# A change to a kernel

A Trainium2 kernel in Tile for eight cores. Each change is traced through the code before it is run; then its result is given, and at the end why.

## The reference

~~~python
import jax, jax.numpy as jnp
from jax import lax
import numpy as np
D_MODEL = 1024
BATCH = 1
SEQ = 1024
DEPTH = 2
N_MIXERS = 2
N_LAYERS_A = (DEPTH + N_MIXERS - 1) // N_MIXERS
N_LAYERS_B = DEPTH // N_MIXERS
LRU_WIDTH = D_MODEL
LRU_HEADS = 4
LRU_HEAD_DIM = LRU_WIDTH // LRU_HEADS
CONV_WIDTH = 4
LRU_C = 8.0
MIN_RAD = 0.9
MAX_RAD = 0.999
POOL_WINDOWS = (2, 4, 8, 16)
POOL_GROUPS = len(POOL_WINDOWS)
POOL_GROUP_DIM = D_MODEL // POOL_GROUPS
D_FF = 4 * D_MODEL
N_MOD = 6
EPS = 1e-6
kernel_name = "hybrid_rglru_multiscale_pool_adaln"
def rms_norm(x, g):
    xf = x.astype(jnp.float32)
    y = xf * lax.rsqrt(jnp.mean(xf * xf, axis=-1, keepdims=True) + EPS)
    return (y * g.astype(jnp.float32)).astype(x.dtype)
def modulate(h, shift, scale):
    return h * (1.0 + scale[:, None, :]) + shift[:, None, :]
def causal_depthwise_conv(x, w, b):
    s = x.shape[1]
    xp = jnp.pad(x, ((0, 0), (CONV_WIDTH - 1, 0), (0, 0)))
    y = xp[:, 0:s] * w[0]
    for k in range(1, CONV_WIDTH):
        y = y + xp[:, k:k + s] * w[k]
    return y + b
def _lru_combine(left, right):
    a1, b1 = left
    a2, b2 = right
    return a1 * a2, a2 * b1 + b2
def block_diag_linear(x, w, b):
    bsz, s, _ = x.shape
    xh = x.reshape(bsz, s, LRU_HEADS, LRU_HEAD_DIM)
    y = jnp.einsum("bshi,hij->bshj", xh, w) + b
    return y.reshape(bsz, s, LRU_WIDTH)
def rg_lru(x, w_a, b_a, w_x, b_x, lam):
    gate_r = jax.nn.sigmoid(block_diag_linear(x, w_a, b_a)).astype(jnp.float32)
    gate_i = jax.nn.sigmoid(block_diag_linear(x, w_x, b_x)).astype(jnp.float32)
    log_a = LRU_C * gate_r * jax.nn.log_sigmoid(lam.astype(jnp.float32))
    a = jnp.exp(log_a)
    mult = jnp.sqrt(-jnp.expm1(2.0 * log_a))
    u = mult * (gate_i * x.astype(jnp.float32))
    _, h = lax.associative_scan(_lru_combine, (a, u), axis=1)
    return h.astype(x.dtype)
def recurrent_mixer(h, w_y, b_y, w_in, b_in, conv_w, conv_b, w_a, b_a, w_x, b_x, lam, w_out, b_out):
    gate_branch = jax.nn.gelu(jnp.einsum("bsd,dw->bsw", h, w_y) + b_y)
    xr = jnp.einsum("bsd,dw->bsw", h, w_in) + b_in
    xr = causal_depthwise_conv(xr, conv_w, conv_b)
    xr = rg_lru(xr, w_a, b_a, w_x, b_x, lam)
    return jnp.einsum("bsw,wd->bsd", xr * gate_branch, w_out) + b_out
def pool_mixer(h, w_pool, pool_scale):
    bsz, s, _ = h.shape
    hf = h.astype(jnp.float32)
    counts = jnp.arange(1, s + 1, dtype=jnp.float32)
    outs = []
    for g, win in enumerate(POOL_WINDOWS):
        xg = hf[..., g * POOL_GROUP_DIM:(g + 1) * POOL_GROUP_DIM]
        cs = jnp.cumsum(xg, axis=1)
        cs_lag = jnp.pad(cs, ((0, 0), (win, 0), (0, 0)))[:, :s]
        mean = (cs - cs_lag) / jnp.minimum(counts, float(win))[None, :, None]
        outs.append(mean - xg)
    pooled = jnp.stack(outs, axis=2).astype(h.dtype)
    mixed = jnp.einsum("bsgi,gij->bsgj", pooled, w_pool).reshape(bsz, s, D_MODEL)
    return mixed * pool_scale
def sq_relu_mlp(h, w1, w2):
    u = jax.nn.relu(jnp.einsum("bsd,df->bsf", h, w1))
    return jnp.einsum("bsf,fd->bsd", u * u, w2)
def setup_float32(seed: int = 0) -> dict:
    key = jax.random.key(0)
    ks = jax.random.split(key, 26)
    f32 = jnp.float32
    nrm = lambda k, shape, s: (jax.random.normal(k, shape, f32) * s)
    d, w, hd, na, nb = D_MODEL, LRU_WIDTH, LRU_HEAD_DIM, N_LAYERS_A, N_LAYERS_B
    rad = jnp.sqrt(jax.random.uniform(ks[15], (na, w), f32, MIN_RAD ** 2, MAX_RAD ** 2))
    return {
        "x": nrm(ks[0], (BATCH, SEQ, d), 1.0),
        "c": nrm(ks[1], (BATCH, d), 1.0),
        "w_mod": nrm(ks[2], (DEPTH, d, N_MOD * d), 0.5 * d ** -0.5),
        "b_mod": nrm(ks[3], (DEPTH, N_MOD * d), 0.02),
        "norm_mix_g": 1.0 + nrm(ks[4], (DEPTH, d), 0.05),
        "norm_ffn_g": 1.0 + nrm(ks[5], (DEPTH, d), 0.05),
        "lru_w_y": nrm(ks[6], (na, d, w), d ** -0.5),
        "lru_b_y": nrm(ks[7], (na, w), 0.02),
        "lru_w_in": nrm(ks[8], (na, d, w), d ** -0.5),
        "lru_b_in": nrm(ks[9], (na, w), 0.02),
        "lru_conv_w": nrm(ks[10], (na, CONV_WIDTH, w), CONV_WIDTH ** -0.5),
        "lru_conv_b": nrm(ks[11], (na, w), 0.02),
        "lru_w_a": nrm(ks[12], (na, LRU_HEADS, hd, hd), hd ** -0.5),
        "lru_b_a": nrm(ks[13], (na, LRU_HEADS, hd), 0.02),
        "lru_w_x": nrm(ks[14], (na, LRU_HEADS, hd, hd), hd ** -0.5),
        "lru_b_x": nrm(ks[16], (na, LRU_HEADS, hd), 0.02),
        "lru_lambda": jnp.log(rad) - jnp.log1p(-rad),
        "lru_w_out": nrm(ks[17], (na, w, d), w ** -0.5),
        "lru_b_out": nrm(ks[18], (na, d), 0.02),
        "pool_w": nrm(ks[19], (nb, POOL_GROUPS, POOL_GROUP_DIM, POOL_GROUP_DIM), POOL_GROUP_DIM ** -0.5),
        "pool_scale": 1.0 + nrm(ks[20], (nb, d), 0.1),
        "ffn_w1": nrm(ks[21], (DEPTH, d, D_FF), d ** -0.5),
        "ffn_w2": nrm(ks[22], (DEPTH, D_FF, d), D_FF ** -0.5),
        "final_norm_g": 1.0 + nrm(ks[23], (d,), 0.05),
    }
def reference_float32(x, c, w_mod, b_mod, norm_mix_g, norm_ffn_g, lru_w_y, lru_b_y, lru_w_in, lru_b_in,
              lru_conv_w, lru_conv_b, lru_w_a, lru_b_a, lru_w_x, lru_b_x, lru_lambda, lru_w_out,
              lru_b_out, pool_w, pool_scale, ffn_w1, ffn_w2, final_norm_g):
    cond = jax.nn.silu(c)
    for i in range(DEPTH):
        mod = jnp.einsum("bd,de->be", cond, w_mod[i]) + b_mod[i]
        sh_m, sc_m, gt_m, sh_f, sc_f, gt_f = jnp.split(mod, N_MOD, axis=-1)
        h = modulate(rms_norm(x, norm_mix_g[i]), sh_m, sc_m)
        j = i // N_MIXERS
        if i % N_MIXERS == 0:
            y = recurrent_mixer(h, lru_w_y[j], lru_b_y[j], lru_w_in[j], lru_b_in[j],
                                lru_conv_w[j], lru_conv_b[j], lru_w_a[j], lru_b_a[j],
                                lru_w_x[j], lru_b_x[j], lru_lambda[j], lru_w_out[j], lru_b_out[j])
        else:
            y = pool_mixer(h, pool_w[j], pool_scale[j])
        x = x + gt_m[:, None, :] * y
        h = modulate(rms_norm(x, norm_ffn_g[i]), sh_f, sc_f)
        x = x + gt_f[:, None, :] * sq_relu_mlp(h, ffn_w1[i], ffn_w2[i])
    return rms_norm(x, final_norm_g)
_drawn_inputs = setup_float32
def setup_float32(seed=0):
    import zlib
    import numpy as np
    out = dict(_drawn_inputs(seed))
    spreads = {}
    factors = {'norm_mix_g': 3.223,
     'lru_b_y': 8.0,
     'lru_b_in': 5.359,
     'lru_conv_b': 5.288,
     'lru_b_a': 8.0,
     'lru_b_x': 8.0,
     'lru_b_out': 8.0,
     'norm_ffn_g': 3.31,
     'pool_scale': 3.232}
    for name, (base, spread) in spreads.items():
        noise = np.random.default_rng([zlib.crc32(name.encode()), seed]).standard_normal(out[name].shape)
        drawn = base * np.exp(spread * noise) if base else spread * noise
        out[name] = __import__('jax').numpy.asarray(drawn.astype(out[name].dtype))
    for name, factor in factors.items():
        out[name] = (out[name] * factor).astype(out[name].dtype)
    return out
def setup_inputs():
    return {k: jnp.asarray(v).astype(jnp.bfloat16) for k, v in setup_float32(0).items()}
def reference(**inputs):
    out = reference_float32(**{k: v.astype(jnp.float32) for k, v in inputs.items()})
    return jax.tree.map(lambda v: v.astype(jnp.bfloat16), out)
~~~

## The kernel

This version passes the check below. Parts that the changes do not touch are left out, as marked.

~~~python
import numpy as np
import ml_dtypes
from concourse import mybir
import concourse.bass as bass
from concourse.libnrt import get_dma_mask_from_physical, logical_to_physical_core_id, PhysicalAddress
F32 = mybir.dt.float32
BF = mybir.dt.bfloat16
ALU = mybir.AluOpType
ACT = mybir.ActivationFunctionType
EPS = 1e-6
WINS = (2, 4, 8, 16)
def input_shard_spec():
    h = "hbm"
    return {
        "lru_w_y": (None, None, h), "lru_w_in": (None, None, h),
        "lru_b_y": (None, h), "lru_b_in": (None, h),
        "lru_conv_w": (None, None, h), "lru_conv_b": (None, h),
        "lru_w_a": (None, h, None, None), "lru_w_x": (None, h, None, None),
        "lru_b_a": (None, h, None), "lru_b_x": (None, h, None),
        "lru_lambda": (None, h), "lru_w_out": (None, h, None),
        "ffn_w1": (None, None, h), "ffn_w2": (None, h, None),
    }
# ... lines 23 to 48 left out
def kernel(tc, ins, outs):
    nc = tc.nc
    out = outs[0]
    POOL = mybir.EngineType.Pool
    EO = {POOL, mybir.EngineType.PE, mybir.EngineType.Activation, mybir.EngineType.DVE}
# ... lines 54 to 57 left out
    pid = nc.sync.partition_id()
# ... lines 59 to 61 left out
    with es:
# ... lines 63 to 68 left out
        V, S, G, PE = nc.vector, nc.scalar, nc.gpsimd, nc.tensor
        def mm(name="mm"):
            return pp.tile([128, 512], F32, name=name, tag="mm")
        def sm(name="sm"):
            return ps.tile([128, 512], F32, name=name, tag="sm")
        def T(shape, dt, name, tag=None):
            return cp.tile(shape, dt, name=name, tag=tag or name)
        SYNC = mybir.DependencyInfo(mybir.DependencyClass.Sync, mybir.DependencyReason.DATA)
        issued = []
        pace = [4]
        def load(dst, src):
            i = nc.sync.dma_start(out=dst, in_=src)
            if len(issued) >= pace[0]:
                tc.add_manual_dep(i.ins, issued[-pace[0]], SYNC, reason="load pacing")
            issued.append(i.ins.name)
            return i
        def after(i, depth):
            issued.extend([i.ins.name] * depth)
            pace[0] = depth
        def load_split(dst, src, n):
            k = dst.shape[1] // n
            for i in range(n):
                load(dst[:, i * k:(i + 1) * k], src[:, i * k:(i + 1) * k])
        rows1 = T([8, 256], F32, "rows1")
        rows2 = T([32, 128], F32, "rows2")
# ... lines 94 to 96 left out
        idf = T([128, 128], F32, "idf")
        G.memset(idf[:], 0.0)
        G.affine_select(out=idf[:], in_=idf[:], compare_op=ALU.not_equal, fill=1.0, base=0,
                        pattern=[[-1, 128]], channel_multiplier=1)
# ... lines 101 to 104 left out
        def table(func):
            S.activation(dum[:], dum[:], func)
        lamr = T([4, 128], BF, "lamr")
        S.dma_start(out=lamr[:], in_=ins["lru_lambda"].rearrange("l (t p) -> (l t) p", p=128))
# ... lines 109 to 121 left out
        G.dma_start(out=bm1[:], in_=ins["b_mod"][0:1, bass.ds(gpid * 256, 256)])
        for i in range(2):
            G.dma_start(out=xt[i], in_=ins["x"][0, bass.ds(gbase + i * 128, 128), :])
        G.dma_start(out=xh[:], in_=ins["x"][0, bass.ds((gbase + 1020) % 1024, 4), :])
        cst = T([128, 32], F32, "cst")
        nc.sync.dma_start(out=cst[:], in_=cst_d[bass.ds(pid, 1), :, :].rearrange("r p c -> (r p) c"))
        prmA = T([24, 128], BF, "prmA")
        prmB = T([44, 128], BF, "prmB")
        def rows_load(tile, srcs):
            a = 0
            for n, src in srcs:
                G.dma_start(out=tile[a:a + n, :], in_=src)
                a += n
# ... lines 135 to 141 left out
        def load_w1(l, hfs=(0, 1), ks=range(8)):
            if hfs[0] == 0:
                w1[l] = wp.tile([128, 8, 2048], BF, name=f"w1_{l}", tag="wff")
            v = ins["ffn_w1"][l].rearrange("(k p) f -> p k f", p=128)
            for hf in hfs:
                for i in ks:
                    load(w1[l][:, i, hf * 1024:(hf + 1) * 1024], v[:, i, hf * 1024:(hf + 1) * 1024])
        def load_w2(l, lo, hi):
            if lo == 0:
                w2[l] = wp.tile([128, 16, 1024], BF, name=f"w2_{l}", tag="wff")
            v = ins["ffn_w2"][l].rearrange("(k p) f -> p k f", p=128)
            for i in range(lo, hi):
                load(w2[l][:, i:i + 1], v[:, i:i + 1])
        idb = T([128, 128], BF, "idb")
        V.tensor_copy(idb[:], idf[:])
        wps0 = [None]
        def warm(n):
            w_ = sm("warm")
            for i in range(n):
                PE.matmul(w_[:, 0:128], lhsT=ones[:], rhs=ones[:], start=True, stop=True)
        with tc.collective(replica_groups=[list(range(8))],
# ... lines 163 to 218 left out
            wmm = wp.tile([128, 8, 1280], BF, name="wmm", tag="wff")
# ... lines 220 to 229 left out
            inc = cc.remote_dma_broadcast_einops(rows1[:], mrow[:], remote_sem=sems[0], repeat="R p f -> S (R p) f")
            cc.wait_inc(sems[0], inc, acquire=[rows1[:]])
            rows_load(prmB, (
                (4, ins["lru_b_a"].rearrange("l h (t p) -> (l h t) p", p=128)),
# ... lines 234 to 244 left out
            def halo_tr():
                for d in range(8):
                    PE.transpose(hxb[:, d, :], xh[:, d * 128:(d + 1) * 128], idb[0:4, 0:4])
            def halo_st():
                for d in range(8):
                    PE.matmul(hsp[:, 0:4], lhsT=ones[:], rhs=hsq[:, d, :], start=d == 0, stop=d == 7)
# ... lines 251 to 256 left out
            def rt_tr(i):
                for d in range(8):
                    rtb = rts[d // 4][:].bitcast(BF).rearrange("p (a c) -> p a c", a=4)
                    PE.transpose(rtb[:, d % 4, i * 128:(i + 1) * 128], xt[i][:, d * 128:(d + 1) * 128], idb[:])
# ... lines 261 to 281 left out
            def ht_tr(i):
                for d in (0, 4, 1, 5, 2, 6, 3, 7):
                    PE.transpose(htb[d // 4][:, d % 4, i * 128:(i + 1) * 128], xn[i][:, d * 128:(d + 1) * 128], idb[:])
# ... lines 285 to 293 left out
            def diag(q):
                V.tensor_scalar(dg[:, q, :], idb[:], PA[:, 4 + q:5 + q], None, ALU.mult)
# ... lines 296 to 310 left out
            PA = T([128, 24], F32, "PA")
# ... lines 312 to 317 left out
            for fp in range(2):
# ... lines 319 to 330 left out
                if fp == 0:
                    ppb = sm("ppb")
                    PE.transpose(ppb[:].bitcast(BF)[:, 0:44], prmB[:], idb[0:44, 0:44])
                    PB = T([128, 44], F32, "PB")
# ... lines 335 to 342 left out
            def wy_mm(f):
                p_ = mm("yg")
                for k in range(8):
                    PE.matmul(p_[:, 0:256], lhsT=wy[:, k, f * 128:(f + 1) * 128], rhs=hT[:, k, 4:260], start=k == 0, stop=k == 7)
                ygp.append(p_)
            xc = T([128, 4, 256], BF, "xc")
            def conv(f):
                p_ = mm("cv") if f < 2 else sm("cv2")
                for k in range(4):
                    PE.matmul(p_[:, 0:256], lhsT=dg[:, k * 4 + f, :], rhs=xr[:, f, 1 + k:257 + k], start=k == 0, stop=k == 3)
                V.tensor_scalar(xc[:, f, :], p_[:, 0:256], PA[:, 20 + f:21 + f], None, ALU.add)
# ... lines 354 to 360 left out
            def gate(f):
                hh, jt = f // 2, f % 2
                p_ = mm("gate")
                for g, w in enumerate((wa, wx)):
                    for it in range(2):
                        PE.matmul(p_[:, g * 256:g * 256 + 256], lhsT=w[:, 2 * hh + it, jt * 128:(jt + 1) * 128],
                                  rhs=xc[:, 2 * hh + it, :], start=it == 0, stop=it == 1)
                S.activation(thr[:, f, :], p_[:, 0:256], ACT.Tanh, bias=bah[:, f:f + 1], scale=0.5, accum_out=thsum[:, f:f + 1])
                S.activation(thi[:, f, :], p_[:, 256:512], ACT.Tanh, bias=bah[:, 4 + f:5 + f], scale=0.5)
            def gate_v(f):
                V.tensor_scalar(thr[:, f, :], thr[:, f, :], 1.0, k2[:, f:f + 1], ALU.add, ALU.mult)
                V.scalar_tensor_tensor(out=uu[:, f, :], in0=thi[:, f, :], scalar=1.0, in1=xc[:, f, :], op0=ALU.add, op1=ALU.mult)
            def head(hh):
                hs_ = slice(2 * hh, 2 * hh + 2)
                S.activation(tl[:, hs_, :], thr[:, hs_, :], ACT.Tanh, scale=-0.5)
                S.activation(av[:, hs_, :], thr[:, hs_, :], ACT.Exp)
            def head_u(hh):
                hs_ = slice(2 * hh, 2 * hh + 2)
                V.scalar_tensor_tensor(out=uu[:, hs_, :], in0=av[:, hs_, :], scalar=1.0, in1=uu[:, hs_, :], op0=ALU.add, op1=ALU.mult)
# ... lines 380 to 398 left out
            P_ = T([128, 4, 256], BF, "P_", tag="xn1")
            def prods(f):
                V.tensor_tensor_scan(P_[:, f, :], av[:, f, :], zcol[:].broadcast_to([128, 256]), 1.0, ALU.mult, ALU.add)
# ... lines 402 to 405 left out
            def mod_mm(q0, n):
                mp = sm("mp")
                for q in range(n):
                    for k in range(8):
                        PE.matmul(mp[:, q:q + 1], lhsT=wmm[:, k, (q0 + q) * 128:(q0 + q + 1) * 128], rhs=condT[:, k:k + 1], start=k == 0, stop=k == 7)
                return mp
            def mod_rows(q0, n, bias, rows, sem, mp):
                if q0 == 0:
                    ms = T([128, n], F32, f"ms{q0}")
# ... lines 415 to 422 left out
                inc = cc.remote_dma_broadcast_einops(rows[:], mr[:], remote_sem=sem, repeat="R q p -> S (R q) p")
                cc.wait_inc(sem, inc, acquire=[rows[:]])
            for hh in range(2):
                S.activation(tl[:, 2 * hh:2 * hh + 2, :], tl[:, 2 * hh:2 * hh + 2, :], ACT.Sqrt)
            mod_rows(0, 4, bm2, rows2, sems[2], mod_mm(0, 4))
            warm(46)
            G.tensor_tensor(uu[:, 1, :], uu[:, 1, :], tl[:, 1, :], ALU.mult)
            G.tensor_tensor(uu[:, 3, :], uu[:, 3, :], tl[:, 3, :], ALU.mult)
            V.tensor_tensor(uu[:, 0, :], uu[:, 0, :], tl[:, 0, :], ALU.mult)
            G.tensor_tensor(uu[:, 2, :], uu[:, 2, :], tl[:, 2, :], ALU.mult)
            for f in (0, 1, 3, 2):
                V.tensor_tensor_scan(tl[:, f, :], av[:, f, :], uu[:, f, :], 0.0, ALU.mult, ALU.add)
            V.tensor_copy(snd[:, 4:8].unsqueeze(2), tl[:, :, 255:256])
            prods(2)
            pt = sm("pt")
            PE.transpose(pt[0:8, 0:128], snd[:], idf[:])
            prow = T([8, 128], F32, "prow")
            gl = T([128, 4, 256], BF, "gl", tag="gl")
            for f in range(4):
                S.activation(gl[:, f, :], ygp[f][:, 0:256], ACT.Gelu_apprx_tanh, bias=PB[:, 8 + f:9 + f])
            prow_i = V.tensor_copy(prow[:], pt[0:8, 0:128])
            prods(3)
            V.tensor_tensor(tl[:, 0, :], tl[:, 0, :], gl[:, 0, :], ALU.mult)
            G.tensor_tensor(P_[:, 0, :], P_[:, 0, :], gl[:, 0, :], ALU.mult)
            G.tensor_tensor(tl[:, 1, :], tl[:, 1, :], gl[:, 1, :], ALU.mult)
            after(prow_i, 4)
            for i in range(4):
                load(wmm[:, 2 * i:2 * i + 2, 512:1280], wmv[1, :, 2 * i:2 * i + 2, bass.ds(pid * 768, 768)])
            load_w1(0, (1,), range(2))
            inc = cc.remote_dma_broadcast_einops(pfx[:], prow[:], remote_sem=sems[1], repeat="R q p -> S (R q) p")
            cc.wait_inc(sems[1], inc, acquire=[pfx[:]])
            for f in range(1, 4):
                G.tensor_tensor(P_[:, f, :], P_[:, f, :], gl[:, f, :], ALU.mult)
            table(ACT.Sqrt)
            qr_f = T([128, 8, 256], BF, "qr_f", tag="xtt")
            qr_l = T([128, 2, 1024], BF, "qr_l", tag="wm1")
            zh = T([16, 1024], BF, "zh")
            ev = T([128, 8, 1024], BF, "ev", tag="ev")
            mp2 = sm("mp2")
            PE.transpose(mp2[:, 0:32], rows2[:], idf[0:32, 0:32])
            warm(20)
            for i in range(4):
                G.memset(ev[:, 2 * i:2 * i + 2, :].bitcast(F32), 0.0)
            G.memset(qr_l[:].bitcast(F32), 0.0)
            pb = sm("pb")
            PE.transpose(pb[:, 0:64], pfx[:], idf[0:64, 0:64])
            warm(14)
            pbv = pb[:, 0:64].rearrange("p (r q) -> p q r", q=8)
            Am = T([128, 4, 8], F32, "Am")
            Em = T([128, 4, 8], F32, "Em")
            def cb(a, b):
                return cst[:, a:b].unsqueeze(1).broadcast_to([128, 4, 8])
            V.tensor_tensor(Am[:], pbv[:, 0:4, :], cb(0, 8), ALU.mult)
            V.tensor_tensor(Am[:], Am[:], cb(8, 16), ALU.add)
            V.tensor_tensor(Em[:], pbv[:, 4:8, :], cb(16, 24), ALU.mult)
            hin = T([128, 4, 8], F32, "hin")
            V.tensor_tensor_scan(hin[:].rearrange("p q r -> p (q r)"), Am[:].rearrange("p q r -> p (q r)"),
                                 Em[:].rearrange("p q r -> p (q r)"), 0.0, ALU.mult, ALU.add)
            yv = T([128, 4, 256], BF, "yv", tag="xn0")
            def yvf(f):
                V.scalar_tensor_tensor(out=yv[:, f, :], in0=P_[:, f, :], scalar=hin[:, f, 7:8], in1=tl[:, f, :], op0=ALU.mult, op1=ALU.add)
            for f in range(4):
                if f > 1:
                    V.tensor_tensor(tl[:, f, :], tl[:, f, :], gl[:, f, :], ALU.mult)
                yvf(f)
            mt2 = T([128, 32], F32, "mt2")
            V.tensor_copy(mt2[:], mp2[:, 0:32])
            gtm0, shf0, scf0, gtf0 = (mt2[:, 8 * i:8 * i + 8] for i in range(4))
            Af = [T([128, 8], F32, f"Af{l}") for l in range(2)]
            shb = [T([128, 8], BF, f"shb{l}") for l in range(2)]
            def ffn_mod(l, sc, sh):
                V.scalar_tensor_tensor(out=Af[l][:], in0=sc, scalar=1.0, in1=PB[:, 12 + 8 * l:20 + 8 * l], op0=ALU.add, op1=ALU.mult)
                V.tensor_copy(shb[l][:], sh)
            ffn_mod(0, scf0, shf0)
            gbo = T([128, 8], F32, "gbo")
            V.scalar_tensor_tensor(out=gbo[:], in0=gtm0, scalar=0.5, in1=PB[:, 28:36], op0=ALU.mult, op1=ALU.mult)
            gth = T([128, 8], F32, "gth")
            V.tensor_scalar(gth[:], gtm0, 0.5, None, ALU.mult)
            loc = [sems[7]]
            def sibling(arm, dst, src, sem):
                peer = int(arm) ^ 1
                pa = PhysicalAddress.from_phys(peer)
                mask = get_dma_mask_from_physical(int(arm), peer)
                cc.remote_dma(dst, src, remote_sem=sem, local_sem=loc[0], pid=pa.pnc, routing_id=pa.rid, dma_engine_mask=mask)
            def pair_send(dst, src, sem):
                for arm in tc.SwitchCoreId([POOL], n=128):
                    sibling(arm, dst, src, sem)
                cc.wait_inc(sem, 16, acquire=[dst])
            xA = T([128, 8, 258], BF, "xA", tag="thr")
            sqb = T([128, 8, 256], BF, "sqb", tag="thi")
# ... lines 513 to 515 left out
            def wop(d):
                o = (d % 4) // 2 * 256
                return wps[2 * (d // 4) + d % 2][:, o:o + 256]
# ... lines 519 to 524 left out
            def qmd(d):
                src = wop(d)
                if d % 2 == 0 or d == 7:
                    return S.activation(qm[:, d, :], src, ACT.Identity, scale=gth[:, d:d + 1], bias=gbo[:, d:d + 1])
                else:
                    return V.tensor_scalar(qm[:, d, :], src, gth[:, d:d + 1], gbo[:, d:d + 1], ALU.mult, ALU.add)
            for i in range(4):
                qmd(2 * i)
                qlast = qmd(2 * i + 1)
                pair_send(qr_m[i][:], qm[:, 2 * i:2 * i + 2, :], sems[3 + i])
            cc.wait_inc(sems[7], 64, acquire_for_writing=[qm[:]])
            for d in (4, 6):
                G.tensor_tensor(x1[:, d:d + 2, :], xTb[:, d:d + 2, :], qm[:, d:d + 2, :], ALU.add)
# ... lines 538 to 542 left out
            def norm_x(d, l):
                S.activation(xA[:, d, 0:256], x1[:, d, :], ACT.Copy, scale=Af[l][:, d:d + 1])
            def norm_sq(d, c=0, eng="GGGGVVSS"):
                if eng[d] == "G":
                    G.tensor_tensor(sqb[:, d, c:256], x1[:, d, c:256], x1[:, d, c:256], ALU.mult)
                elif eng[d] == "V":
                    V.tensor_tensor(sqb[:, d, c:256], x1[:, d, c:256], x1[:, d, c:256], ALU.mult)
                else:
                    S.activation(sqb[:, d, c:256], x1[:, d, c:256], ACT.Square)
# ... lines 552 to 554 left out
            def ffn_up(l, extra=None):
                s_ = rot.tile([128, 256], F32, name="s_", tag="s_", bufs=1)
                NG = 5
                grp = [mm("up") for _ in range(NG)]
                stp = sm("stp")
                def stat(k):
                    PE.matmul(stp[:, 0:256], lhsT=ones[:], rhs=sqb[:, k, :], start=k == 0, stop=k == 1)
# ... lines 562 to 565 left out
                def second():
                    while pend:
                        f, t_ = pend.pop()
                        if f % 2:
                            S.activation(t_[:], t_[:], ACT.Relu)
                            S.activation(us[:, f, :], t_[:], ACT.Square)
                        else:
                            V.scalar_tensor_tensor(out=us[:, f, :], in0=t_[:], scalar=0.0, in1=t_[:], op0=ALU.max, op1=ALU.mult)
                def evac(f, p_):
                    S.copy(cv[l][:, f:f + 1], p_[:, 256:257])
                    t_ = rot.tile([128, 256], BF, name="t_", tag="t_", bufs=3)
                    V.scalar_tensor_tensor(out=t_[:], in0=s_[:], scalar=cv[l][:, f:f + 1], in1=p_[:, 0:256], op0=ALU.mult, op1=ALU.add)
                    second()
                    pend.append((f, t_))
                for k in range(8):
                    for f in range(NG):
                        PE.matmul(grp[f][:, 0:257], lhsT=w1[l][:, k, f * 128:(f + 1) * 128], rhs=xA[:, k, 0:257], start=k == 0, stop=k == 7)
                    if k == 7 - l:
                        stat(0)
                        stat(1)
                mse = rot.tile([128, 256], F32, name="mse", tag="mse", bufs=1)
                mses[0] = mse
                V.tensor_scalar(mse[:], stp[:, 0:256], 1.0 / 1024, EPS, ALU.mult, ALU.add)
                S.activation(s_[:], mse[:], ACT.Sqrt)
                for f in range(NG):
                    evac(f, grp[f])
                for f in range(NG, 16):
                    p_ = mm("up2")
                    for k in range(8):
                        PE.matmul(p_[:, 0:257], lhsT=w1[l][:, k, f * 128:(f + 1) * 128], rhs=xA[:, k, 0:257], start=k == 0, stop=k == 7)
                    evac(f, p_)
                    if extra is not None:
                        extra(f)
                second()
                return mse
        gbc = T([128, 1024], BF, "gbc", tag="xh")
        bandG = T([128, 4, 256], BF, "bandG", tag="xn1")
        bandA = T([128, 4, 256], BF, "bandA", tag="xn2")
        bfx = T([128, 4, 32], BF, "bfx")
        wpl = T([128, 8, 256], BF, "wpl")
        after(qlast, 4)
        load_w1(0, (1,), range(2, 8))
        load_w2(0, 0, 16)
        with tc.collective(replica_groups=[list(range(8))], shared_outs=[rows3[:], qr_f[:], qr_l[:], zh[:], ev[:]], sems=24) as cc1:
            cc = cc1
            sf, sz, sl_, sg = list(cc.sems[0:5]), cc.sems[5], list(cc.sems[6:10]) + [cc.sems[19]], list(cc.sems[10:18])
            lf, lz, lq, lg = cc.sems[20:24]
            loc[0] = lf
            for d in range(8):
# ... lines 615 to 618 left out
            load(gbc[:], ins["final_norm_g"][:].partition_broadcast(128))
            load(bandG[:], band_d[:, :, :])
            load(bfx[:], first_d[bass.ds(pid, 1), :, :, :].rearrange("r p g c -> (r p) g c"))
            load(wpl[:], ins["pool_w"][0].rearrange("g (i p) j -> p (g i) j", p=128))
            pace[0] = 3
            load_w1(1)
            for d in range(8):
                norm_sq(d, eng="GGVSVVSS")
            mt3 = T([128, 48], F32, "mt3")
            shm1, scm1, gtm1, shf1, scf1, gtf1 = (mt3[:, 8 * i:8 * i + 8] for i in range(6))
            A1 = T([128, 8], F32, "A1")
            gs1 = T([128, 8], F32, "gs1")
            wpA = wpl
            g_hi = T([48, 128], BF, "g_hi", tag="prmB")
            g_lo = T([48, 128], BF, "g_lo", tag="prmA")
            def layer1_mod(f):
                if f == 6:
                    mod_rows(4, 6, bm3, rows3, cc.sems[18], mp1)
                if f != 13:
                    return
                mp3 = sm("mp3")
                PE.transpose(mp3[:, 0:48], rows3[:], idf[0:48, 0:48])
                V.tensor_copy(mt3[:], mp3[:, 0:48])
# ... lines 642 to 649 left out
            r2 = rot.tile([128, 256], F32, name="r2", tag="jk", bufs=1)
# ... lines 651 to 654 left out
            def arrive(ds):
                for d in ds:
                    V.tensor_tensor(xb2[:, d, :], x1[:, d, :], qr_f[:, d, :], ALU.add)
                    S.activation(sqb[:, d, :], xb2[:, d, :], ACT.Square)
            def arrive2(ds):
                for d in ds:
                    V.tensor_tensor(x2[:, d, :], x1[:, d, :], qr_f[:, d, :], ALU.add)
            pieces = ((0, 1), (2, 3), (4, 5), (6,), (7,))
            for i, ds in enumerate(pieces):
# ... lines 664 to 677 left out
                if i:
                    if i < 4:
                        arrive(pieces[i - 1])
                    if i < 3:
                        arrive2(pieces[i - 1])
            cc.wait_inc(lf, 16 * len(pieces), acquire_for_writing=[qf[:]])
            sst = sm("sst")
            gps = []
            zps = [[mm("z") for _ in range(2)] for _ in range(2)]
            def zmm(g):
                for tt in range(2):
                    for i in range(2):
                        PE.matmul(zps[tt][g // 2][:, (g % 2) * 256:(g % 2) * 256 + 256], lhsT=xb2[:, 2 * g + i, tt * 128:(tt + 1) * 128],
                                  rhs=wpA[:, 2 * g + i, :], start=i == 0, stop=i == 1)
            zs = [T([128, 1024], BF, f"zs{tt}", tag=("xr", "xc")[tt]) for tt in range(2)]
            zmm(0)
            zmm(1)
            S.copy(zs[0][:, 0:512], zps[0][0][:])
            V.tensor_copy(zs[1][:, 0:512], zps[1][0][:])
            zmm(2)
            def sstm(ds):
                for d in ds:
                    for tt in range(2):
                        PE.matmul(sst[:, tt:tt + 1], lhsT=sqb[:, d, tt * 128:(tt + 1) * 128], rhs=ones[:, 0:1],
                                  start=d == 0 and tt == 0, stop=d == 7, skip_group_check=True)
            sstm(range(6))
            arrive((6,))
            gtb = T([128, 1024], F32, "gtb", tag="tl")
            for half in range(2):
                gp = mm("gp")
                for t in range(4):
                    R = 40 + 4 * half + t
                    for i, part in enumerate((g_hi, g_lo)):
                        PE.matmul(gp[:, t * 128:(t + 1) * 128], lhsT=idb[0:48, R:R + 1].broadcast_to([48, 128]), rhs=part[:], start=i == 0, stop=i == 1)
                gps.append(gp)
            arrive((7,))
            V.tensor_copy(zs[1][:, 512:768], zps[1][1][:, 0:256])
            S.copy(zs[0][:, 512:768], zps[0][1][:, 0:256])
            for d in range(4, 8):
                G.tensor_tensor(x2[:, d, :], x1[:, d, :], qr_f[:, d, :], ALU.add)
            sstm((6, 7))
            zmm(3)
            rst = T([128, 2], F32, "rst")
            V.tensor_scalar(rst[:], sst[:, 0:2], 1.0 / 1024, EPS, ALU.mult, ALU.add)
            S.activation(rst[:], rst[:], ACT.Sqrt)
            V.reciprocal(rst[:], rst[:])
            V.tensor_scalar(bandA[:], bandA[:], rst[:, 0:1], None, ALU.mult)
            for tt in range(2):
                S.copy(zs[tt][:, 768:1024], zps[tt][1][:, 256:512])
            zhs = T([128, 1024], BF, "zhs", tag="gl")
            G.tensor_scalar(zhs[96:128, :], zs[1][96:128, :], rst[96:128, 1:2], None, ALU.mult)
            V.tensor_scalar(bandG[:, :, 0:128], bandG[:, :, 0:128], rst[:, 1:2], None, ALU.mult)
            for half in range(2):
                S.copy(gtb[:, half * 512:(half + 1) * 512], gps[half][:])
            for arm in tc.SwitchCoreId([POOL], n=128):
                r = arm.logical % 8
                tgt = logical_to_physical_core_id(arm.logical - r + (r + 2) % 8, arm.node_id_4)
                pa = PhysicalAddress.from_phys(tgt)
                zmask = get_dma_mask_from_physical(int(arm), tgt)
                cc.remote_dma(zh[:], zhs[112:128, :], remote_sem=sz, local_sem=lz, pid=pa.pnc, routing_id=pa.rid, dma_engine_mask=zmask)
                cc.wait_inc(lz, bin(zmask).count("1"), acquire_for_writing=[zhs[112:128, :]])
                src = logical_to_physical_core_id(arm.logical - r + (r + 6) % 8, arm.node_id_4)
                cc.wait_inc(sz, bin(get_dma_mask_from_physical(src, int(arm))).count("1"), acquire=[zh[:]])
            x3 = x1
            pos = []
            for jp in range(4):
                p_ = mm("po")
                pos.append(p_)
                for tt in (0, 1):
                    for a in range(2):
                        jt = 2 * jp + a
                        js = slice(jt * 128, (jt + 1) * 128)
                        if tt:
                            PE.matmul(p_[:, a * 256 + 128:a * 256 + 256], lhsT=zs[1][:, js], rhs=bandG[:, jp, 0:128], start=False, stop=True, skip_group_check=True)
                        else:
                            PE.matmul(p_[:, a * 256:a * 256 + 256], lhsT=zs[0][:, js], rhs=bandA[:, jp, :], start=a == 0, stop=False, skip_group_check=True)
            V.tensor_copy(xA[:, :, 256:257], shb[1][:].unsqueeze(2))
            hp = sm("hp")
            for jt in range(8):
                PE.matmul(hp[:, jt * 16:jt * 16 + 16], lhsT=zh[:, jt * 128:(jt + 1) * 128], rhs=bfx[0:16, jt // 2, 16:32], start=True, stop=True, skip_group_check=True)
            warm(14)
            hq = T([128, 8, 16], F32, "hq")
            def edge(ds, v):
                return v[:, ds].unsqueeze(2).broadcast_to([128, 4, 16])
            for d in range(8):
                xi = V.scalar_tensor_tensor(out=x3[:, d, :], in0=pos[d // 2][:, (d % 2) * 256:(d % 2) * 256 + 256], scalar=gs1[:, d:d + 1], in1=x2[:, d, :], op0=ALU.mult, op1=ALU.add)
                if d == 5:
                    after(xi, 4)
                S.activation(xA[:, d, 16:256], x3[:, d, 16:256], ACT.Copy, scale=Af[1][:, d:d + 1])
                if d % 4 == 3:
                    ds = slice(d - 3, d + 1)
                    if d == 3:
                        V.tensor_tensor(hq[:], hp[:, 0:128].rearrange("p (d c) -> p d c", c=16), gs1[:].unsqueeze(2).broadcast_to([128, 8, 16]), ALU.mult)
                    V.tensor_tensor(x3[:, ds, 0:16], x3[:, ds, 0:16], hq[:, ds], ALU.add)
                    V.tensor_tensor(xA[:, ds, 0:16], x3[:, ds, 0:16], edge(ds, Af[1]), ALU.mult)
# ... lines 773 to 809 left out
            def down(i):
                tt, c0, n = parts[i]
                sl = slice(c0, c0 + n)
                p_ = mm("dn1")
                for f in range(16):
                    PE.matmul(p_[:, 0:n], lhsT=us[:, f, tt * 128:(tt + 1) * 128], rhs=w2[1][:, f, sl], start=f == 0, stop=f == 15)
                ev_ = V.scalar_tensor_tensor(out=q1[:, tt, sl], in0=p_[:, 0:n], scalar=rt1[:, tt:tt + 1], in1=gtb[:, sl], op0=ALU.mult, op1=ALU.mult)
                for arm in tc.SwitchCoreId([POOL], n=128):
                    pr = slice(64, 128) if arm.logical % 2 == 0 else slice(0, 64)
                    sibling(arm, qr_l[pr, tt, sl], q1[pr, tt, sl], sl_[i])
                cc.wait_inc(sl_[i], 16, acquire=[qr_l[:, tt, sl]])
                return ev_
            def own(i):
                tt, c0, n = parts[i]
                sl = slice(c0, c0 + n)
                V.tensor_tensor(x4[tt][:, sl], xtm[:, tt, sl], q1[:, tt, sl], ALU.add)
            def recv(i):
                tt, c0, n = parts[i]
                sl = slice(c0, c0 + n)
                V.tensor_tensor(x4[tt][:, sl], x4[tt][:, sl], qr_l[:, tt, sl], ALU.add)
                jk = T([128, 512], BF, "jkk", tag="gl") if i < 4 else T([128, 128], BF, "jk4", tag="prmB")
                if i == 4:
                    V.scalar_tensor_tensor(out=jk[:, 0:n], in0=x4[tt][:, sl], scalar=1.0, in1=x4[tt][:, sl], op0=ALU.mult, op1=ALU.mult, accum_out=fs[:, tt, i % 2 * 2 + i // 4:i % 2 * 2 + i // 4 + 1])
                else:
                    S.activation(jk[:, 0:n], x4[tt][:, sl], ACT.Square, accum_out=fs[:, tt, i % 2 * 2:i % 2 * 2 + 1])
            def premul(tt, half):
                hsl = slice(half * 512, half * 512 + 512)
                G.tensor_tensor(x4[tt][:, hsl], x4[tt][:, hsl], gbc[:, hsl], ALU.mult)
            def rstd(tt):
                V.reduce_sum(fr[:, tt:tt + 1], fs[:, tt, :], axis=mybir.AxisListType.X)
                S.activation(fr[:, tt:tt + 1], fr[:, tt:tt + 1], ACT.Sqrt, scale=1.0 / 1024, bias=epst[:])
                V.reciprocal(fr[:, tt:tt + 1], fr[:, tt:tt + 1])
            def scaled(tt, half):
                hsl = slice(half * 512, half * 512 + 512)
                S.activation(fo[:, tt, hsl], x4[tt][:, hsl], ACT.Copy, scale=fr[:, tt:tt + 1])
            def gather(tt):
                for arm in tc.SwitchCoreId([POOL], n=128):
# ... lines 847 to 851 left out
                    if r:
                        mask = get_dma_mask_from_physical(int(arm), phys[0])
                        cc.remote_dma(ev[pr, 2 * j + tt, :], fo[pr, tt, :], remote_sem=sg[4 * tt + j], local_sem=lg, pid=pa.pnc, routing_id=pa.rid, dma_engine_mask=mask)
                        if tt:
                            cc.wait_inc(lg, 2 * bin(mask).count("1"), acquire_for_writing=[fo[pr, :, :]])
                    else:
                        for q in range(4):
                            n = sum(bin(get_dma_mask_from_physical(phys[2 * q + e], int(arm))).count("1") for e in range(2) if 2 * q + e)
                            cc.wait_inc(sg[4 * tt + q], n, acquire=[ev[:, 2 * q + tt, :]])
            def store(tt, gate=None):
                def put(out, in_):
                    i = nc.sync.dma_start(out=out, in_=in_)
                    if gate is not None:
                        tc.add_manual_dep(i.ins, gate.ins.name, SYNC, reason="the last exchange goes first")
                with tc.If(pid == 0):
                    put(out=ov[0:64, tt, :], in_=fo[0:64, tt, :])
                    put(out=ov[64:128, tt, :], in_=ev[64:128, tt, :])
                    for q in range(1, 4):
                        put(out=ov[:, 2 * q + tt, :], in_=ev[:, 2 * q + tt, :])
# ... lines 871 to 874 left out
            premul(0, 0)
            own(1)
            recv(1)
            premul(0, 1)
            rstd(0)
            scaled(0, 0)
            scaled(0, 1)
            down(2)
            gather(0)
            own(2)
            recv(2)
            down(3)
            gate4 = down(4)
            cc.wait_inc(lq, 16 * len(parts), acquire_for_writing=[q1[:]])
            store(0, gate4)
            premul(1, 0)
            own(3)
            recv(3)
            own(4)
            recv(4)
            rstd(1)
            scaled(1, 0)
            V.scalar_tensor_tensor(out=fo[:, 1, 512:1024], in0=x4[1][:, 512:1024], scalar=fr[:, 1:2], in1=gbc[:, 512:1024], op0=ALU.mult, op1=ALU.mult)
            gather(1)
            store(1)
~~~

## The check

Each version is built for the chip and then run in the instruction-level simulator with its race detector on. The run must end, and the outputs must be finite and agree with the reference within bounds. A version can fail by a data race, a semaphore race, a deadlock, NaN or inf, wrong values, a read of memory that it has not written, or a refusal by the build. The simulator fills memory that was never written with NaN and refuses most reads of bytes that still belong to an earlier tile. Tile gives a tile its slot at its first write; tiles of one tag take their slots in the order in which the code first writes them, while other ready work may be reordered; a deadlock over slots is found when the kernel is built. The race detector takes semaphore waits and drains, with what follows from them, as order. Queue order serves between TensorE's matmuls and transposes, except in the row-tile case below; on another engine it does not order a compute instruction's write after an earlier compute instruction's read, whatever the distance. It also counts as data races, when nothing orders them, two engines on one PSUM bank and 32-partition quadrant, reads included; two matmuls from different row tiles of one tiling mode into one bank and quadrant; and two Pool instructions in which different Q7 cores both read or both write the same 16 partitions, the cores being counted from each operand's start partition. A wait on an engine's compute instruction covers its earlier compute instructions. Most reads of SBUF or PSUM bytes last written under another tensor's name are refused, padding included.

## Change 1, to the kernel above

~~~diff
--- before.py
+++ after.py
@@ -436,6 +436,8 @@
             prods(2)
             pt = sm("pt")
             PE.transpose(pt[0:8, 0:128], snd[:], idf[:])
+            mp2 = sm("mp2")
+            PE.transpose(mp2[:, 0:32], rows2[:], idf[0:32, 0:32])
             prow = T([8, 128], F32, "prow")
             gl = T([128, 4, 256], BF, "gl", tag="gl")
             for f in range(4):
@@ -443,6 +445,20 @@
             prow_i = V.tensor_copy(prow[:], pt[0:8, 0:128])
             prods(3)
             V.tensor_tensor(tl[:, 0, :], tl[:, 0, :], gl[:, 0, :], ALU.mult)
+            mt2 = T([128, 32], F32, "mt2")
+            V.tensor_copy(mt2[:], mp2[:, 0:32])
+            gtm0, shf0, scf0, gtf0 = (mt2[:, 8 * i:8 * i + 8] for i in range(4))
+            Af = [T([128, 8], F32, f"Af{l}") for l in range(2)]
+            shb = [T([128, 8], BF, f"shb{l}") for l in range(2)]
+            def ffn_mod(l, sc, sh):
+                V.scalar_tensor_tensor(out=Af[l][:], in0=sc, scalar=1.0, in1=PB[:, 12 + 8 * l:20 + 8 * l], op0=ALU.add, op1=ALU.mult)
+                V.tensor_copy(shb[l][:], sh)
+            ffn_mod(0, scf0, shf0)
+            gbo = T([128, 8], F32, "gbo")
+            V.scalar_tensor_tensor(out=gbo[:], in0=gtm0, scalar=0.5, in1=PB[:, 28:36], op0=ALU.mult, op1=ALU.mult)
+            gth = T([128, 8], F32, "gth")
+            V.tensor_scalar(gth[:], gtm0, 0.5, None, ALU.mult)
+            V.tensor_tensor(tl[:, 2, :], tl[:, 2, :], gl[:, 2, :], ALU.mult)
             G.tensor_tensor(P_[:, 0, :], P_[:, 0, :], gl[:, 0, :], ALU.mult)
             G.tensor_tensor(tl[:, 1, :], tl[:, 1, :], gl[:, 1, :], ALU.mult)
             after(prow_i, 4)
@@ -456,17 +472,15 @@
             table(ACT.Sqrt)
             qr_f = T([128, 8, 256], BF, "qr_f", tag="xtt")
             qr_l = T([128, 2, 1024], BF, "qr_l", tag="wm1")
-            zh = T([16, 1024], BF, "zh")
+            zh = T([16, 1026], BF, "zh")
             ev = T([128, 8, 1024], BF, "ev", tag="ev")
-            mp2 = sm("mp2")
-            PE.transpose(mp2[:, 0:32], rows2[:], idf[0:32, 0:32])
             warm(20)
             for i in range(4):
                 G.memset(ev[:, 2 * i:2 * i + 2, :].bitcast(F32), 0.0)
             G.memset(qr_l[:].bitcast(F32), 0.0)
             pb = sm("pb")
             PE.transpose(pb[:, 0:64], pfx[:], idf[0:64, 0:64])
-            warm(14)
+            warm(21)
             pbv = pb[:, 0:64].rearrange("p (r q) -> p q r", q=8)
             Am = T([128, 4, 8], F32, "Am")
             Em = T([128, 4, 8], F32, "Em")
@@ -482,22 +496,9 @@
             def yvf(f):
                 V.scalar_tensor_tensor(out=yv[:, f, :], in0=P_[:, f, :], scalar=hin[:, f, 7:8], in1=tl[:, f, :], op0=ALU.mult, op1=ALU.add)
             for f in range(4):
-                if f > 1:
+                if f == 3:
                     V.tensor_tensor(tl[:, f, :], tl[:, f, :], gl[:, f, :], ALU.mult)
                 yvf(f)
-            mt2 = T([128, 32], F32, "mt2")
-            V.tensor_copy(mt2[:], mp2[:, 0:32])
-            gtm0, shf0, scf0, gtf0 = (mt2[:, 8 * i:8 * i + 8] for i in range(4))
-            Af = [T([128, 8], F32, f"Af{l}") for l in range(2)]
-            shb = [T([128, 8], BF, f"shb{l}") for l in range(2)]
-            def ffn_mod(l, sc, sh):
-                V.scalar_tensor_tensor(out=Af[l][:], in0=sc, scalar=1.0, in1=PB[:, 12 + 8 * l:20 + 8 * l], op0=ALU.add, op1=ALU.mult)
-                V.tensor_copy(shb[l][:], sh)
-            ffn_mod(0, scf0, shf0)
-            gbo = T([128, 8], F32, "gbo")
-            V.scalar_tensor_tensor(out=gbo[:], in0=gtm0, scalar=0.5, in1=PB[:, 28:36], op0=ALU.mult, op1=ALU.mult)
-            gth = T([128, 8], F32, "gth")
-            V.tensor_scalar(gth[:], gtm0, 0.5, None, ALU.mult)
             loc = [sems[7]]
             def sibling(arm, dst, src, sem):
                 peer = int(arm) ^ 1
@@ -585,10 +586,10 @@
                         stat(1)
                 mse = rot.tile([128, 256], F32, name="mse", tag="mse", bufs=1)
                 mses[0] = mse
-                V.tensor_scalar(mse[:], stp[:, 0:256], 1.0 / 1024, EPS, ALU.mult, ALU.add)
-                S.activation(s_[:], mse[:], ACT.Sqrt)
+                S.activation(s_[:], stp[:, 0:256], ACT.Sqrt, scale=1.0 / 1024, bias=epst[:])
                 for f in range(NG):
                     evac(f, grp[f])
+                V.tensor_scalar(mse[:], stp[:, 0:256], 1.0 / 1024, EPS, ALU.mult, ALU.add)
                 for f in range(NG, 16):
                     p_ = mm("up2")
                     for k in range(8):
@@ -623,7 +624,7 @@
             pace[0] = 3
             load_w1(1)
             for d in range(8):
-                norm_sq(d, eng="GGVSVVSS")
+                norm_sq(d, eng="GGVSVVSV")
             mt3 = T([128, 48], F32, "mt3")
             shm1, scm1, gtm1, shf1, scf1, gtf1 = (mt3[:, 8 * i:8 * i + 8] for i in range(6))
             A1 = T([128, 8], F32, "A1")
@@ -689,12 +690,14 @@
                     for i in range(2):
                         PE.matmul(zps[tt][g // 2][:, (g % 2) * 256:(g % 2) * 256 + 256], lhsT=xb2[:, 2 * g + i, tt * 128:(tt + 1) * 128],
                                   rhs=wpA[:, 2 * g + i, :], start=i == 0, stop=i == 1)
-            zs = [T([128, 1024], BF, f"zs{tt}", tag=("xr", "xc")[tt]) for tt in range(2)]
+            zs = [T([128, 1024 + 2 * tt], BF, f"zs{tt}", tag=("xc", "xr")[tt]) for tt in range(2)]
             zmm(0)
             zmm(1)
             S.copy(zs[0][:, 0:512], zps[0][0][:])
             V.tensor_copy(zs[1][:, 0:512], zps[1][0][:])
             zmm(2)
+            for tt in range(2):
+                S.copy(zs[tt][:, 512:768], zps[tt][1][:, 0:256])
             def sstm(ds):
                 for d in ds:
                     for tt in range(2):
@@ -711,22 +714,20 @@
                         PE.matmul(gp[:, t * 128:(t + 1) * 128], lhsT=idb[0:48, R:R + 1].broadcast_to([48, 128]), rhs=part[:], start=i == 0, stop=i == 1)
                 gps.append(gp)
             arrive((7,))
-            V.tensor_copy(zs[1][:, 512:768], zps[1][1][:, 0:256])
-            S.copy(zs[0][:, 512:768], zps[0][1][:, 0:256])
+            zmm(3)
+            sstm((6, 7))
             for d in range(4, 8):
                 G.tensor_tensor(x2[:, d, :], x1[:, d, :], qr_f[:, d, :], ALU.add)
-            sstm((6, 7))
-            zmm(3)
             rst = T([128, 2], F32, "rst")
-            V.tensor_scalar(rst[:], sst[:, 0:2], 1.0 / 1024, EPS, ALU.mult, ALU.add)
-            S.activation(rst[:], rst[:], ACT.Sqrt)
-            V.reciprocal(rst[:], rst[:])
-            V.tensor_scalar(bandA[:], bandA[:], rst[:, 0:1], None, ALU.mult)
-            for tt in range(2):
-                S.copy(zs[tt][:, 768:1024], zps[tt][1][:, 256:512])
-            zhs = T([128, 1024], BF, "zhs", tag="gl")
-            G.tensor_scalar(zhs[96:128, :], zs[1][96:128, :], rst[96:128, 1:2], None, ALU.mult)
-            V.tensor_scalar(bandG[:, :, 0:128], bandG[:, :, 0:128], rst[:, 1:2], None, ALU.mult)
+            zrs = zs[1][:, 1024:1026].bitcast(F32)
+            V.tensor_copy(zs[1][:, 768:1024], zps[1][1][:, 256:512])
+            S.activation(rst[:], sst[:, 0:2], ACT.Sqrt, scale=1.0 / 1024, bias=epst[:])
+            S.copy(zs[0][:, 768:1024], zps[0][1][:, 256:512])
+            V.reciprocal(zrs, rst[:, 1:2])
+            V.reciprocal(rst[:, 0:1], rst[:, 0:1])
+            for gs_ in (slice(0, 1), slice(1, 4)):
+                V.tensor_scalar(bandA[:, gs_], bandA[:, gs_], rst[:, 0:1], None, ALU.mult)
+                V.tensor_scalar(bandG[:, gs_, 0:128], bandG[:, gs_, 0:128], zrs, None, ALU.mult)
             for half in range(2):
                 S.copy(gtb[:, half * 512:(half + 1) * 512], gps[half][:])
             for arm in tc.SwitchCoreId([POOL], n=128):
@@ -734,10 +735,12 @@
                 tgt = logical_to_physical_core_id(arm.logical - r + (r + 2) % 8, arm.node_id_4)
                 pa = PhysicalAddress.from_phys(tgt)
                 zmask = get_dma_mask_from_physical(int(arm), tgt)
-                cc.remote_dma(zh[:], zhs[112:128, :], remote_sem=sz, local_sem=lz, pid=pa.pnc, routing_id=pa.rid, dma_engine_mask=zmask)
-                cc.wait_inc(lz, bin(zmask).count("1"), acquire_for_writing=[zhs[112:128, :]])
+                cc.remote_dma(zh[:], zs[1][112:128, :], remote_sem=sz, local_sem=lz, pid=pa.pnc, routing_id=pa.rid, dma_engine_mask=zmask)
+                cc.wait_inc(lz, bin(zmask).count("1"), acquire_for_writing=[zs[1][112:128, :]])
                 src = logical_to_physical_core_id(arm.logical - r + (r + 6) % 8, arm.node_id_4)
                 cc.wait_inc(sz, bin(get_dma_mask_from_physical(src, int(arm))).count("1"), acquire=[zh[:]])
+            hb = T([16, 4, 16], BF, "hb", tag="prmA")
+            G.tensor_scalar(hb[:], bfx[0:16, :, 16:32], zh[:, 1024:1026].bitcast(F32), None, ALU.mult)
             x3 = x1
             pos = []
             for jp in range(4):
@@ -754,7 +757,7 @@
             V.tensor_copy(xA[:, :, 256:257], shb[1][:].unsqueeze(2))
             hp = sm("hp")
             for jt in range(8):
-                PE.matmul(hp[:, jt * 16:jt * 16 + 16], lhsT=zh[:, jt * 128:(jt + 1) * 128], rhs=bfx[0:16, jt // 2, 16:32], start=True, stop=True, skip_group_check=True)
+                PE.matmul(hp[:, jt * 16:jt * 16 + 16], lhsT=zh[:, jt * 128:(jt + 1) * 128], rhs=hb[:, jt // 2, :], start=True, stop=True, skip_group_check=True)
             warm(14)
             hq = T([128, 8, 16], F32, "hq")
             def edge(ds, v):
@@ -884,13 +887,13 @@
             own(2)
             recv(2)
             down(3)
+            own(3)
             gate4 = down(4)
             cc.wait_inc(lq, 16 * len(parts), acquire_for_writing=[q1[:]])
             store(0, gate4)
             premul(1, 0)
-            own(3)
+            own(4)
             recv(3)
-            own(4)
             recv(4)
             rstd(1)
             scaled(1, 0)
~~~

### Trace

**Step 1. The hunks.**
- (a) `mp2` and its transpose move up behind `pt` (PSUM tag `sm`).
- (b) `mt2`, `Af`, `shb`, `gbo`, `gth` move up. The multiply `tl[:, 2, :]` by `gl` moves ahead of the prefix exchange.
- (c) `zh` becomes [16, 1026]. `warm(14)` becomes `warm(21)`.
- (d) The old `mt2` block goes, and the loop multiplies only at `f == 3`.
- (e) In `ffn_up`, `s_` is taken straight from `stp`, and `mse` is computed after the first evacuations.
- (f) `norm_sq` for d = 7 goes from ScalarE to VectorE.
- (g) `zs` tags swap and `zs[1]` gets 1026 columns. Columns 512:768 are copied earlier, on ScalarE.
- (h) `zmm(3)` and `sstm((6, 7))` move, `rst` is rewritten, `zrs` is new, `zhs` goes, and the band scaling is split.
- (i) The remote DMA sends `zs[1][112:128, :]`. New `hb` (tag `prmA`) is the rhs of `hp`.
- (j) `own(3)` and `own(4)` move earlier.

**Step 2. Does the early `mp2` block anything?** `mod_rows(0, 4, bm2, rows2, sems[2], ...)` issues the broadcast and `cc.wait_inc(sem, inc, acquire=[rows[:]])` before this point, so `rows2` has an ordered writer. The order of first writes under `sm` stays `pt`, `mp2`, warm, `pb`, warm. `pt` is released by the `prow` copy, which stands before the `mt2` copy and does not need `rows2`. `mp2` is now released earlier than before. The prefix broadcast reads only `prow` and needs no later PE result, so no cycle forms between cores.

**Step 3. Are the operands of the moved block ready?** `PB` is made in the `fp == 0` branch, far earlier. `gtm0`, `scf0` and `shf0` are slices of `mt2`, written on the line before. `ffn_mod` and `gth` keep their names for later use. For `tl`: `snd` copies column 255 of `tl` before any of the multiplies, so the raw state is what gets sent. Trips: f = 0 is multiplied on VectorE, f = 1 on GpSimd, f = 2 in the new line, f = 3 in the loop. Each is multiplied exactly once before `yvf(f)`. The new line follows the four Gelu instructions in program order.

**Step 4. Is `s_` the same value?** Before, it was sqrt(stp/1024 + EPS). Now ACTIVATE computes func(scale * in + bias) with scale 1/1024 and bias `epst`, and `rstd` uses `epst` in the same role. The definition of `epst` is among the left-out lines, so its place before the first `ffn_up` cannot be checked here. The operand is legal: ScalarE may read PSUM, and the Trainium skill gives per-partition bias pointers.

**Step 5. Is `mse` read before its new write?** The five `evac(f, grp[f])` calls use `s_`, `cv` and the group bank, not `mse`. `mses[0] = mse` only stores the handle. `extra(f)` is first called at f = 5, after the new line, and the return is later still. `stp` holds its `sm` slot until VectorE has gone through five evacuations. Those need `s_`, `cv`, the `t_` and `us` tiles and `mm` banks, so they cannot wait for a new `sm` tile. ScalarE and VectorE reads of that one bank are serialized by dependencies. Closed on the printed lines; `ffn_up` is partly left out.

**Step 6. Do the `zs` tiles fit their slots?** `xc` is [128, 4, 256] bf16, 2048 bytes, and `zs[0]` is 1024 * 2 = 2048. `conv` reads `xr[:, f, 1 + k:257 + k]`, at k = 3 up to column 260, so `xr` is at least 4 * 260 * 2 = 2080 bytes. `zs[1]` is 1026 * 2 = 2052. The swap is what makes it fit. `zh` grows by 4 bytes before padding, and `zhs` was in the shared tag `gl`.

**Step 7. Is `zs[1]` fully written before the send?** Columns 0:512 come from VectorE, 512:768 from the new ScalarE copy, 768:1024 from VectorE, and 1024:1026 from `V.reciprocal(zrs, rst[:, 1:2])`. All are under the name `zs[1]`, all precede the remote DMA in program order, and the source AP spans them. The byte offset 2048 and the pitch of 2052 are multiples of 4, so the fp32 view is aligned in every partition. The source [16, 1026] matches `zh[:]`.

**Step 8. Does the PSUM order hold?** `zmm(2)` fills columns 0:256 of `zps[0][1]` and `zps[1][1]`. The two ScalarE copies read them, then `zmm(3)` writes 256:512 in the same banks. Its `start` clears bits, not data, and the first group is finished, so nothing is lost. The bank dependency puts the matmuls behind the copies. `zmm(3)` reads `xb2` 6 and 7, which `arrive((6,))` and `arrive((7,))` write beforehand. `sstm` still has one start, at d = 0, tt = 0, and d runs 0 to 5, then 6, 7. The `po` tiles need the `z` banks back; their last readers, the 768:1024 copies, come before.

**Step 9. Is the scaling algebra kept?** `rst` column 0 is inverted in place and scales `bandA`. Column 1 is inverted into `zrs` and scales `bandG` columns 0:128. Slices 0:1 and 1:4 cover groups 0 to 3 once each. For the halo, the old product was (zs * r)^T times bfx. The new one is zs^T times (r * bfx), with r on the token partition. Partition 112 + p lands in row p together with its own r, so the sum over p is equal apart from rounding.

**Step 10. Is `hb` legal and ordered?** All operands are SBUF and start at partition 0, so GpSimd may touch them and Q7 core 0 handles the 16 rows, as in the 128-partition ops. `zh` is acquired whole by the `sz` wait before it. `hb` is 4 * 16 * 2 = 128 bytes against 256 for `prmA`, and the last printed reads of `g_lo` are the `gp` matmuls, earlier in program order. `hb[:, jt // 2, :]` is [16, 16] with index 0 to 3, fully written.

**Step 11. Can later writers overtake the DMA read of `zs[1]`?** `cc.wait_inc(lz, ..., acquire_for_writing=[zs[1][112:128, :]])` covers exactly the bytes read. The increments follow the mask's bit count, untouched by the wider row.

**Step 12. Can the packed fp32 hurt as bf16?** Its low half may look like a bf16 NaN. No compute instruction reads columns 1024:1026 as bf16: the matmuls stop at column 1024, and `hb` reads the fp32 view. The DMA has equal dtypes and copies bytes. Whether the simulator inspects DMA values is not printed; a small risk remains.

**Step 13. The tail.** `own(3)` follows `down(3)`, which writes its `q1` columns. `own(4)` follows `down(4)` and precedes `recv(4)`; its `x4` columns differ from those of `recv(3)`. Each `own` precedes its `recv`. `norm_sq` at d = 7 writes the same bytes on VectorE.

**Step 14. Weighing.** No fault was found. The riskiest new access is the send of `zs[1]` with its packed scale, closed by the `V.reciprocal(zrs, ...)` line ahead of it and the `lz`/`sz` waits. What remains open is the unseen place of `epst` and the treatment of the packed bits. The forecast is a pass.

Verdict before the run: it passes the check (chance of passing: 84 in 100).

### Result

The version produced NaN or inf.

~~~text
concourse.bass_interp.WorkerFailure: Worker process crashed during simulation: 5 (exit code 1), 6 (exit code 1)
Worker 5 raised bass_rust.NonfiniteError: zs1_2591 has 1 nan elements, 0.0060916179337231965%
(The other workers' errors are in this exception's `raised`, and on stderr.)
~~~

## Trying a fix

Step 12 named this risk. Worker 5's 0.00609% is one element in 16416 = 16 * 1026, the `zs[1][112:128, :]` source read as bf16, likely a half of the packed scale. The repair must move scale and rows as fp32 words, so `zh` becomes fp32.

~~~diff
--- before.py
+++ after.py
@@ -473,5 +473,5 @@
             qr_f = T([128, 8, 256], BF, "qr_f", tag="xtt")
             qr_l = T([128, 2, 1024], BF, "qr_l", tag="wm1")
-            zh = T([16, 1026], BF, "zh")
+            zh = T([16, 513], F32, "zh")
             ev = T([128, 8, 1024], BF, "ev", tag="ev")
             warm(20)
@@ -736,10 +736,10 @@
                 pa = PhysicalAddress.from_phys(tgt)
                 zmask = get_dma_mask_from_physical(int(arm), tgt)
-                cc.remote_dma(zh[:], zs[1][112:128, :], remote_sem=sz, local_sem=lz, pid=pa.pnc, routing_id=pa.rid, dma_engine_mask=zmask)
+                cc.remote_dma(zh[:], zs[1][112:128, :].bitcast(F32), remote_sem=sz, local_sem=lz, pid=pa.pnc, routing_id=pa.rid, dma_engine_mask=zmask)
                 cc.wait_inc(lz, bin(zmask).count("1"), acquire_for_writing=[zs[1][112:128, :]])
                 src = logical_to_physical_core_id(arm.logical - r + (r + 6) % 8, arm.node_id_4)
                 cc.wait_inc(sz, bin(get_dma_mask_from_physical(src, int(arm))).count("1"), acquire=[zh[:]])
             hb = T([16, 4, 16], BF, "hb", tag="prmA")
-            G.tensor_scalar(hb[:], bfx[0:16, :, 16:32], zh[:, 1024:1026].bitcast(F32), None, ALU.mult)
+            G.tensor_scalar(hb[:], bfx[0:16, :, 16:32], zh[:, 512:513], None, ALU.mult)
             x3 = x1
             pos = []
@@ -758,5 +758,5 @@
             hp = sm("hp")
             for jt in range(8):
-                PE.matmul(hp[:, jt * 16:jt * 16 + 16], lhsT=zh[:, jt * 128:(jt + 1) * 128], rhs=hb[:, jt // 2, :], start=True, stop=True, skip_group_check=True)
+                PE.matmul(hp[:, jt * 16:jt * 16 + 16], lhsT=zh[:, jt * 64:(jt + 1) * 64].bitcast(BF), rhs=hb[:, jt // 2, :], start=True, stop=True, skip_group_check=True)
             warm(14)
             hq = T([128, 8, 16], F32, "hq")
~~~

A pair of finite bf16 values read as fp32 takes its exponent from the upper one, so it is finite, and word 512 is the finite scale itself. Size stays 16 rows of 2052 bytes and the semaphore counts stay. New risks are a bitcast source in `cc.remote_dma`, unseen uses of `zh` in left-out lines, and a race that the early stop hid, perhaps around `hb`. A pass is more likely than not. Chance of passing: 85 in 100.

The patched version passed the check.

The run confirms that the send passes once it is viewed as fp32; the patched version was not run on a chip. The patch moves the same bytes as before, so it only quiets the check, and it gives up no overlap and no part of the change. The try's "must move scale and rows as fp32 words" is too strong: any encoding that is finite in the operand's dtype would do. The change's other hunks passed together, none tested alone.

## Why change 1 failed

The deciding rule follows from the failure's count, taken in bf16 elements: a DMA source is judged in the dtype of the view through which it is read, here bf16, though the transfer only copies bytes. Before the change the scale stayed in the fp32 tile `rst`, and `zhs` held only products written as bf16. On a chip the bytes would arrive unchanged and `hb` reads the pair as fp32, so only the checker objects (not run).

The trace in hindsight. Step 12 went wrong in its weighing. It saw the place, "Its low half may look like a bf16 NaN", then let it stand as "a small risk remains". It left open whether a DMA operand is inspected and still called the risk small, although the check lists NaN or inf as a failure of its own beside wrong values.

It also never estimated the odds. If the low halves are spread evenly and independently, 256 of 65536 patterns are nonfinite in bf16, which is 1 in 256. With 16 sent rows on each of 8 cores there are 128 sent scales, or half a nonfinite element expected. That is not small. The printed slice `zs[1][112:128, :]` and the bf16 declaration of the tile were enough for this count.

Step 14 carried the same dismissal into the verdict. Step 7's alignment and write-coverage facts hold, but full coverage does not make the bf16 view finite. Step 6's "The swap is what makes it fit" lacks its reason: a tag's slot takes the size of its largest tile, so the swap spares the `xc` slot from growing.

To carry over. When a change bitcasts fp32 values into a bf16 tile, list every read of those bytes in the tile's own dtype, DMA sources included, and count the chance that a low half is a bf16 NaN or inf.
